# A change to a kernel

A Trainium2 kernel in raw Bass. Each change is traced through the code before it is run; then its result is given, and at the end why.

## The inputs

From the reference program:

~~~python
D_MODEL = 1024
BATCH = 1
SEQ = 256
DEPTH = 2
N_META = 16
BLOCK = 128
SSD_HEADS = 8
SSD_HEAD_DIM = 64
SSD_D = SSD_HEADS * SSD_HEAD_DIM
SSD_GROUPS = 2
SSD_STATE = 64
SSD_CONV = 4
SSD_CONV_DIM = SSD_D + 2 * SSD_GROUPS * SSD_STATE
FOX_HEADS = 4
FOX_HEAD_DIM = 64
FOX_D = FOX_HEADS * FOX_HEAD_DIM
MLA_HEADS = 4
MLA_Q_LORA = 256
MLA_KV_LORA = 128
MLA_NOPE = 64
MLA_ROPE = 32
MLA_V = 64
MLA_D = MLA_HEADS * MLA_V
ROPE_THETA = 10000.0
D_MIX = SSD_D + FOX_D + MLA_D
IN_SIZES = [SSD_D, SSD_CONV_DIM, SSD_HEADS,
            FOX_D, FOX_D, FOX_D, FOX_HEADS,
            MLA_Q_LORA, MLA_KV_LORA, MLA_ROPE]
N_IN = sum(IN_SIZES)
IN_SPLITS = [int(s) for s in np.cumsum(IN_SIZES)[:-1]]
D_FF = 2816
ALPHA = (2 * DEPTH) ** 0.25
BETA = (8 * DEPTH) ** -0.25
EPS = 1e-5
POOL_WIDTH = D_MODEL // 4
FOURIER_WIDTH = D_MODEL // 4
ATTN_WIDTH = D_MODEL // 2
POOL_WINDOWS = (2, 4, 8, 16)
N_POOL_GROUPS = len(POOL_WINDOWS)
POOL_GROUP_DIM = POOL_WIDTH // N_POOL_GROUPS
def setup_inputs(seed=0):
    out = dict(first_inputs(seed))
    for name, value in second_inputs(seed + 1).items():
        if name != "x":
            out[name + "_2"] = value
    return out
def setup_inputs(seed=0):
    import zlib
    import numpy as np
    out = dict(_drawn_inputs(seed))
    spreads = {}
    factors = {'conv_b': 3.887,
     'd_skip': 8.0,
     'ssd_norm_g': 5.646,
     'mla_q_norm_g': 8.0,
     'mla_kv_norm_g': 8.0,
     'lam_k1_2': 5.152,
     'lam_k2_2': 8.0}
    for name, (base, spread) in spreads.items():
        noise = np.random.default_rng([zlib.crc32(name.encode()), seed]).standard_normal(out[name].shape)
        drawn = base * np.exp(spread * noise) if base else spread * noise
        out[name] = __import__('jax').numpy.asarray(drawn.astype(out[name].dtype))
    for name, factor in factors.items():
        out[name] = (out[name] * factor).astype(out[name].dtype)
    return out
~~~

## The kernel

This version passes the check below. Parts that the changes do not touch are left out, as marked.

~~~python
from collections import namedtuple
from contextlib import ExitStack
import numpy as np
import concourse.bass as bass
from concourse import mybir
F32 = mybir.dt.float32
F32R = mybir.dt.float32r
ALU = mybir.AluOpType
ACT = mybir.ActivationFunctionType
AX_X = mybir.AxisListType.X
P = 128
D = 1024
# ... lines 13 to 15 left out
N_META = 16
T1 = SEQ + N_META
# ... lines 18 to 51 left out
QTILES = [(0, N_META), (N_META, P), (N_META + P, P)]
OUT_T = [T1, T2]
Q_FIRST = [0, 1]
RESID_BLOCK = 12
QUERY_BLOCKS = (*FQ, *range(Z0, Z0 + 4))
def first_token(l, i):
    return N_META * Q_FIRST[l] if i in QUERY_BLOCKS else 0
KEYS = [t + n for t, n in QTILES]
S_COL = [0, KEYS[0], KEYS[0] + KEYS[1]]
S_W = sum(KEYS)
PT_K1, PT_META, PT_END1, PT_END2, PT_W = 2 * P, 3 * P, 3 * P + N_META, 3 * P + N_META + 48, 4 * P
# ... lines 63 to 84 left out
for _name, _w in (("ident", 128), ("onesD", 128), ("ones256", 128), ("ones128", 128), ("eps1", 1), ("eps2", 1), ("one", 1),
# ... lines 86 to 94 left out
def shape_constants():
    c = np.zeros((P, CONSTS_W), np.float32)
    def put(name, a, rows=slice(0, P)):
        a = np.asarray(a, np.float64).astype(np.float32)
        c[rows, CC[name]:CC[name] + a.shape[1]] = a
    put("ident", np.eye(P))
# ... lines 101 to 108 left out
    put("rep", np.tile(np.eye(32), (1, 4)), slice(0, 32))
    put("reprot", np.tile(r32, (1, 4)), slice(0, 32))
# ... lines 111 to 117 left out
        for pair in range(4):
            sel[row + pair, pair] = 1.0
        for pair in range(2):
# ... lines 121 to 154 left out
        self.sem, self.per_layer, self.start = sem, per_layer, start
    def at(self, layer, n):
        return layer * self.per_layer + (n + self.start)
def build(nc, hidden0, w_up, w_down, w_in1, w_out1, w_in2, w_out2, prm1, prm2, consts, out):
    with ExitStack() as ctx:
# ... lines 160 to 163 left out
        def signal(name, per_layer, start=0):
            return Signal(sem(name), per_layer, start)
# ... lines 166 to 198 left out
        ps = ctx.enter_context(nc.psum_tensor("ps", [P, 8, 512], F32))
# ... lines 200 to 210 left out
        def con(name, w=128, rows=slice(0, P)):
            return cst[rows, CC[name]:CC[name] + w]
        def par(table, name, k=0, w=1, rows=slice(0, P)):
# ... lines 214 to 252 left out
        ident = con("ident")
# ... lines 254 to 301 left out
        normed = sem("normed")
        out_ready = sem("out_ready")
        h_ready = sem("h_ready")
        h_scaled = sem("h_scaled")
        spread = sem("spread")
        rows_copied = sem("rows_copied")
        xh_ready = sem("xh_ready")
        CREDIT, START = 2, 1
        NH = FOX_HEADS + MLA_HEADS
        PAIRS = NH // 2
        conv_seed = signal("conv_seed", 6)
        conv_done = signal("conv_done", 1)
        xc_ready = signal("xc_ready", 1)
        proj_scaled = signal("proj_scaled", IN1)
        proj_ready = signal("proj_ready", IN1)
        rows_u = signal("rows_u", 1)
        rows_ln = signal("rows_ln", 1)
        rows_ready = signal("rows_ready", 1)
        mla_sq = signal("mla_sq", 1)
        mla_sum = signal("mla_sum", 1)
        mla_ss = signal("mla_ss", 1)
        mla_rstd = signal("mla_rstd", 1)
        cqn_ready = signal("cqn_ready", 1)
        kr_raw = signal("kr_raw", 1)
        kr_ready = signal("kr_ready", 1)
        uq_done = signal("uq_done", 1)
        ukv_done = signal("ukv_done", 1)
        qn_ready = signal("qn_ready", 1)
        kv_ready = signal("kv_ready", 1)
        qrot_done = signal("qrot_done", 1)
        qr_ready = signal("qr_ready", 1)
        vf_t = signal("vf_t", 2)
        vf_ready = signal("vf_ready", 2)
        o_copied = signal("o_copied", 3)
        xs_t = signal("xs_t", 3)
        tok_ready = signal("tok_ready", 3)
        rows_t = signal("rows_t", 1)
        tokrow_ready = signal("tokrow_ready", 1)
        g_ready = signal("g_ready", 1)
        g_masked = signal("g_masked", 1)
        decay = signal("decay", 4)
        ssd_w = signal("ssd_w", 4)
        y_ready = signal("y_ready", 4)
        y_taken = signal("y_taken", 4)
        yz_ready = signal("yz_ready", 4)
        sqy_ready = signal("sqy_ready", 2)
        yss_ready = signal("yss_ready", 1)
        yrstd_ready = signal("yrstd_ready", 1)
        ssd_cat = signal("ssd_cat", 4)
        s_ready = signal("s_ready", PAIRS)
        nm_ready = signal("nm_ready", NH)
        exp_done = signal("exp_done", NH)
# ... lines 354 to 359 stand in the diff
        folded = signal("folded", 1)
        pq_done = signal("pq_done", 1)
        pq_ready = signal("pq_ready", 1)
        uv_done = signal("uv_done", 1)
        cosine_ready = signal("cosine_ready", 1)
        f2_ready = signal("f2_ready", 1)
        f3_done = signal("f3_done", 1)
        a_t = signal("a_t", 1)
        a_tok = signal("a_tok", 1)
        pm_done = signal("pm_done", 1)
        pm_ready = signal("pm_ready", 1)
        py_done = signal("py_done", 1)
        v_t = signal("v_t", ATT_HEADS)
        v_ready = signal("v_ready", ATT_HEADS)
        lam_dot = signal("lam_dot", 1)
        lam_exp = signal("lam_exp", 1)
        s2_ready = signal("s2_ready", ATT_HEADS)
        nm2_ready = signal("nm2_ready", 4 * ATT_HEADS)
        exp2_done = signal("exp2_done", ATT_HEADS)
        a2_ready = signal("a2_ready", ATT_HEADS)
        t2_ready = signal("t2_ready", ATT_HEADS)
        at2_ready = signal("at2_ready", ATT_HEADS)
        o2_ready = signal("o2_ready", ATT_HEADS)
        o2_sq = signal("o2_sq", ATT_HEADS)
        o2_ss = signal("o2_ss", 2)
        o2_rstd = signal("o2_rstd", 3)
        att_cat = signal("att_cat", ATT_HEADS)
        cat2_hi = signal("cat2_hi", KD)
        xc = take(6, T1)
        xtok = take(3, 512)
        tok_cum = take(3, 64)
        tok_dt = take(3, 64)
        vfox = take(3, 256)
        vmla = take(3, 256)
        cqn = take(3, T1)
        qn = take(2, T1)
        qr = take(T1)
        kn = take(2, T1)
        kr = take(T1)
        qraw = take(T1)
        row_u = take(T1)
        row_l = take(T1)
        row_sp = take(T1)
        row_cum = take(T1)
        prob = take(4, S_W)
        ptr = take(2, PT_W)
        rot_t = prob.rearrange("p a w -> p (a w)")[:, 3 * T1:5 * T1].rearrange("p (a t) -> p a t", a=2)
        lat_sq = prob.rearrange("p a w -> p (a w)")[:, 0:3 * T1].rearrange("p (a t) -> p a t", a=3)
        ssd_sq = (silu, prod)
        decays = cst[:, CC_FIRST:CC_FIRST + SSD_HEADS * S_W].rearrange("p (h w) -> p h w", h=SSD_HEADS)
        gmask = cst[:, CC_FIRST + SSD_HEADS * S_W:CC_FIRST + (SSD_HEADS + 2) * S_W].rearrange("p (g w) -> p g w", g=2)
        assert CC_FIRST + (SSD_HEADS + 2) * S_W <= CC_W
# ... lines 412 to 433 left out
        ROWS = slice(ROW0, P)
        head_rows = lambda hh: slice(64 * (hh % 2), 64 * (hh % 2) + 64)
# ... lines 436 to 452 left out
        IN_BANKS, PAIR_BANK, T_BANK = 3, 3, 5
# ... lines 454 to 509 left out
        def _(pe):
            mm = nc.tensor.matmul
            tr = nc.tensor.transpose
# ... lines 513 to 536 left out
            def first_pair(turn, event, bank, T, xs=None, before={}, order=range(KD), ready=x_ready):
                xa, xb = xs or x_of(T)
                pe.wait_ge(lo_done, turn * 4 + 2)
                for n, k in enumerate(order):
# ... lines 541 to 543 left out
                    for u in range(2):
                        high, low = (narrow_at(w, TIGHT, 0, u)[:, k, :] for w in (w_hi, w_lo))
                        last = three(ps[:, bank + u, 0:T], high, low, xa[:, k, 0:T], xb[:, k, 0:T],
# ... lines 547 to 684 left out
            def mixer1(l, turn0, event):
# ... lines 686 to 700 left out
                def rotary_key():
                    pe.wait_ge(proj_ready.sem, proj_ready.at(l, MISC + 1))
                    krope = pj[0:ROPE, MISC, :]
                    mm(ps[:, 3, 0:T1], con("rep", rows=slice(0, ROPE)), krope, start=True, stop=True)
                    mm(ps[:, 4, 0:T1], con("reprot", rows=slice(0, ROPE)), krope, start=True, stop=True)\
                        .then_inc(kr_raw.sem, 1)
                def token_rows():
                    pe.wait_ge(rows_ready.sem, rows_ready.at(l, 1))
                    for i, (t, n) in enumerate(TILES):
                        for r, src in enumerate((row_cum, row_sp)):
                            c = (2 * i + r) * 64
                            last = tr(ps[0:n, 7, c:c + 64], src[ROWS, t:t + n], ident[ROWS, ROWS])
# ... lines 713 to 737 left out
                def token_inputs():
                    pe.wait_ge(xc_ready.sem, xc_ready.at(l, 1))
                    pe.wait_ge(qr_ready.sem, qr_ready.at(l, 1))
                    for i, (t, n) in enumerate(TILES):
                        for c in range(4):
                            last = tr(ps[0:n, X_BANK[i], P * c:P * c + P], xc[:, c, t:t + n], ident)
                        last.then_inc(xs_t.sem, 1)
                def ssd_g():
                    pe.wait_ge(tok_ready.sem, tok_ready.at(l, 2))
                    for i, (t, n) in enumerate(TILES):
                        for g in range(2):
                            rows = slice(64 * g, 64 * g + 64)
                            last = mm(ps[0:n, T_BANK + g, TRI[i]:TRI[i] + TRI_W[i]], xc[rows, 4, t:t + n], xc[rows, 5, t:T1],
                                      start=True, stop=True)
                    last.then_inc(g_ready.sem, 1)
                def ssd_y(c):
# ... lines 754 to 757 left out
                    if c == 2:
                        pe.wait_ge(proj_scaled.sem, proj_scaled.at(l, 18))
                        pe.wait_ge(pt_ready.sem, pt_ready.at(l, 3))
# ... lines 761 to 778 left out
                def fox_values(c):
                    pe.wait_ge(proj_ready.sem, proj_ready.at(l, FV[c] + 1))
                    if c == 0:
                        pe.wait_ge(tok_ready.sem, tok_ready.at(l, 3))
                    else:
                        pe.wait_ge(o_copied.sem, o_copied.at(l, 3))
                    for i, (t, n) in enumerate(TILES):
                        last = tr(ps[0:n, V_BANK, P * i:P * i + P], pj[:, FV[c], t:t + n], ident)
                    last.then_inc(vf_t.sem, 1)
                def att_s(pair):
                    if pair == 0:
                        pe.wait_ge(kr_ready.sem, kr_ready.at(l, 1))
                        pe.wait_ge(qr_ready.sem, qr_ready.at(l, 1))
                    else:
                        pe.wait_ge(nm_ready.sem, nm_ready.at(l, 2 * pair))
                    fox, half = pair % 2 == 1, pair // 2
                    if fox:
                        pe.wait_ge(proj_ready.sem, proj_ready.at(l, FK[half] + 1))
                    heads = (2 * pair, 2 * pair + 1)
                    order = (2, 1, 0)[:3 - Q_FIRST[l]]
                    def dst(i, e):
                        return ps[0:QTILES[i][1], PAIR_BANK + e, S_COL[i]:S_COL[i] + KEYS[i]]
                    for i in order:
                        (t, n), kw = QTILES[i], KEYS[i]
                        for e, n_ in enumerate(heads):
                            hr = head_rows(n_)
                            if fox:
                                q, k = pj[hr, FQ[half], t:t + n], pj[hr, FK[half], 0:kw]
                            else:
                                q, k = qn[hr, half, t:t + n], kn[hr, half, 0:kw]
                            mm(dst(i, e), q, k, start=i == 2, stop=False)
                    for i in order[::-1]:
                        (t, n), kw = QTILES[i], KEYS[i]
                        for e, n_ in enumerate(heads):
                            if not fox:
                                r0 = ROPE * (2 * half + e)
                                q, k = qr[r0:r0 + ROPE, t:t + n], kr[r0:r0 + ROPE, 0:kw]
                            else:
                                rr = slice(ROW_GROUP[e], ROW_GROUP[e] + 32)
                                c0 = P * (4 + half)
                                q, k = con("sel", 6 * P)[rr, c0:c0 + n], row_cum[rr, 0:kw]
                            last = mm(dst(i, e), q, k, start=False, stop=i == 2)
                    last.then_inc(s_ready.sem, 1)
                def att_t(pair):
                    pe.wait_ge(p_ready.sem, p_ready.at(l, pair + 1))
                    if pair == 0:
                        pe.wait_ge(g_masked.sem, g_masked.at(l, 1))
                    else:
                        pe.wait_ge(pt_ready.sem, pt_ready.at(l, pair))
                    ends = slice(64, P)
                    c1, c2 = S_COL[1], S_COL[2]
                    for e in range(2):
                        bank, p = T_BANK + e, prob[:, (2 * pair + e) % 4, :]
# ... lines 832 to 846 stand in the diff
                        pe.wait_ge(o_copied.sem, o_copied.at(l, pair))
                    else:
                        pe.wait_ge(vf_ready.sem, vf_ready.at(l, 2))
                    v, half = vfox if pair % 2 else vmla, pair // 2
                    heads = [(ps[64 * e:64 * e + 64, O_BANK[pair], :], ptr[:, e, :],
                              slice(HD * (2 * half + e), HD * (2 * half + e) + HD)) for e in range(2)]
                    t1, t2 = QTILES[1][0], QTILES[2][0]
                    for o, p, hd in heads:
                        mm(o[:, t1:T1], v[:, 0, hd], p[:, 0:2 * P], start=True, stop=False)
                    for o, p, hd in heads:
                        mm(o[:, t2:T1], v[:, 1, hd], p[:, PT_K1:PT_K1 + P], start=False, stop=False)
                    for o, p, hd in heads:
                        mm(o[:, t2 - N_META:t2], v[0:N_META, 1, hd], p[0:N_META, PT_END1 + 48:PT_END1 + 64],
                           start=False, stop=False)
                    for o, p, hd in heads:
                        last = mm(o[:, T1 - N_META:T1], v[0:N_META, 2, hd], p[0:N_META, PT_W - N_META:PT_W],
                                  start=False, stop=True)
                    if Q_FIRST[l] == 0:
                        for o, p, hd in heads:
                            last = mm(o[:, 0:N_META], v[0:N_META, 0, hd], p[0:N_META, PT_META:PT_END1], start=True, stop=True)
                    last.then_inc(o_ready.sem, 1)
                first_pair(turn0, event, 0, N1, None,
                           {3: lambda: mean(l * 3, T1), 5: lambda: level_variance(l * 3, T1)})
                blocks(2, 4)
                rotary_key()
                latent_sums()
                block(5)
                token_rows()
                block(6)
                up_queries()
                block(7)
                block(8)
                up_keys_values()
                block(9)
                block(10)
                rotate_queries()
                block(11)
                att_s(0)
                block(12)
                att_s(1)
                block(13)
                token_inputs()
                block(14)
                ssd_g()
                att_s(2)
                block(15)
                att_t(0)
                fox_values(0)
                block(16)
                att_o(0)
                att_t(1)
                att_s(3)
# ... lines 899 to 910 left out
            def mixer2(l, turn0, event, norm):
# ... lines 912 to 922 left out
                def token_sums():
                    pe.wait_ge(pq_ready.sem, pq_ready.at(l, 1))
                    for e, (name, bank) in enumerate((("cs", 6), ("ss", 7))):
                        for b in range(2):
                            last = mm(ps[:, bank, HALF * b:HALF * (b + 1)], pq[:, 2 * e + b, :], con(name, HALF),
# ... lines 928 to 937 left out
                def a_transposes():
                    pe.wait_ge(proj2_ready.sem, proj2_ready.at(l, IN2))
                    pe.wait_ge(v_ready.sem, v_ready.at(l, ATT_HEADS))
                    for b in range(2):
                        for i in range(2):
                            c = 256 * b + P * i
                            last = tr(ps[:, 7, c:c + P], pj[:, A0 + b, P * i:P * i + P], ident)
# ... lines 945 to 973 left out
                def v_transposes(hh):
# ... lines 975 to 977 left out
                    for i in range(2):
                        c = 256 * (hh % 2) + P * i
                        last = tr(ps[:, 7, c:c + P], pj[:, V[hh], P * i:P * i + P], ident)
                    last.then_inc(v_t.sem, 1)
                def att_t(hh):
# ... lines 983 to 985 left out
                    for i in range(2):
                        for k in range(2):
                            c = 256 * k + P * i
                            last = tr(ps[:, T2_BANK, c:c + P], attn[:, hh % 2, i, P * k:P * k + P], ident)
# ... lines 990 to 1084 left out
        def _(act):
            fn = nc.scalar.activation
            def hi_unit(j, u, width, place=TIGHT):
                if width == W_NARROW:
                    fn(narrow_at(w_hi, place, j, u), narrow_raw(j, u), ACT.Copy).then_inc(hi_done, 1)
                else:
                    c = slice(u * width, (u + 1) * width)
                    fn(w_hi[:, j, c], raw[:, j, c], ACT.Copy).then_inc(hi_done, 1)
# ... lines 1093 to 1112 left out
            def first_cast(it, j, T):
                act.wait_ge(first_products, it * 2 + j + 1)
                f = slice(it * 2 + j, it * 2 + j + 1)
                src = pj[:, j:j + 1, 0:T] if it == 0 else prod[:, j:j + 1, 0:T]
                fn(hid_of(T)[0][:, f, 0:T], src, ACT.Copy).then_inc(first_casts, 1)
# ... lines 1118 to 1204 left out
            def plain_columns(gain, bias, T):
                plain_hi, _ = plain_of(T)
                for n, name in enumerate((bias, gain)):
                    fn(plain_hi[:, :, T + n:T + n + 1], plain_par(name, 0, KD).rearrange("p (k a) -> p k a", a=1), ACT.Copy)
# ... lines 1209 to 1246 left out
            def level_norm(norm, next_turn, T):
                act.wait_ge(mean_ready, norm + 1)
                fn(neg_mean[:, 0:T], ps[:, 6, 0:T], ACT.Copy, scale=-1.0)
# ... lines 1250 to 1255 left out
            def level_up(q, turn0, level, T):
# ... lines 1257 to 1260 left out
                def pair(it, j, width):
# ... lines 1262 to 1271 left out
                    f = slice(f, f + 1) if isinstance(f, int) else bass.ds(f, 1)
                    fn(hid_of(T)[0][:, f, 0:T], prod[:, j:j + 1, 0:T], ACT.Copy).then_inc(cast_done, 1)
# ... lines 1274 to 1283 left out
            def before_mixer_down(turn0, norm, T):
                for m in range(KD):
                    last = m == KD - 1
                    split_next(turn0 + m // 2, m % 2, W_NARROW if last else W_WIDE)
                    if last:
                        for n, name in enumerate(("ln1b", "ln1g")):
                            fn(x_hi[:, :, T + n:T + n + 1], par(P1, name, 0, KD).rearrange("p (k a) -> p k a", a=1), ACT.Copy)
# ... lines 1291 to 1297 left out
            def crossing_norm(norm, next_turn, T):
                act.wait_ge(mean_ready, norm + 1)
                fn(neg_mean[:, 0:T], ps[:, 6, 0:T], ACT.Copy, scale=-1.0).then_inc(mean_negated, 1)
# ... lines 1301 to 1356 left out
            def mixer1(l, turn0):
                def weights(unit):
                    hi_next(turn0 * 4 + unit, BESIDE_274 if unit < IN1 else TIGHT)
# ... lines 1360 to 1366 left out
                    act.drain()
                    fn(row_l[ROWS, :], row_l[ROWS, :], ACT.Exp, scale=-1.0)
                    fn(acoef[ROWS, :], par(P1, "alog", rows=ROWS), ACT.Exp)
                    act.drain()
                    fn(row_l[ROWS, :], row_l[ROWS, :], ACT.Ln, bias=con("one", 1, ROWS)).then_inc(rows_ln.sem, 1)
                def latent_squares():
                    act.drain()
                    fn(lat_sq, pj[:, CKV:CKV + 3, :], ACT.Square).then_inc(mla_sq.sem, 1)
                def latent_rstd():
                    act.wait_ge(mla_ss.sem, mla_ss.at(l, 1))
                    fn(std[:, :, :], ps[:, 5:7, 0:T1], ACT.Ln, bias=con("eps1", 1))
                    act.drain()
                    fn(std[:, :, :], std[:, :, :], ACT.Exp, scale=-0.5).then_inc(mla_rstd.sem, 1)
                def seed(c):
                    act.drain()
                    fn(xc[:, c, :], pj[:, XBC0 + c, :], ACT.Identity, bias=par(P1, "convb", c),
                       scale=par(P1, "convw", CONV * c + CONV - 1)).then_inc(conv_seed.sem, 1)
                def queries():
                    act.wait_ge(uq_done.sem, uq_done.at(l, 1))
                    m0 = first_token(l, FQ[0])
                    fn(qn[:, :, m0:T1], ps[:, 5:7, m0:T1], ACT.Copy)
                    fn(qraw[:, m0:T1], ps[:, 7, m0:T1], ACT.Copy).then_inc(qn_ready.sem, 1)
                def silus():
                    act.drain()
                    act.wait_ge(conv_done.sem, conv_done.at(l, 1))
                    fn(xc, xc, ACT.Silu).then_inc(xc_ready.sem, 1)
                    load_log_exp()
                def gates():
                    for i in range(Z0, Z0 + 4):
                        act.wait_ge(proj_scaled.sem, proj_scaled.at(l, i + 1))
                        kept_tokens = pj[:, i, first_token(l, i):T1]
                        fn(kept_tokens, kept_tokens, ACT.Silu, bias=wblk[:, i:i + 1]).then_inc(proj_ready.sem, 1)
                    load_log_exp()
                def decay_pair(pair):
                    if pair == 0:
                        act.wait_ge(tokrow_ready.sem, tokrow_ready.at(l, 1))
                        act.wait_ge(spread, (l + 1) * 16 * len(TILES))
                    for e in range(2):
                        for i, (t, n) in enumerate(TILES):
                            d = decays[0:n, 2 * pair + e, TRI[i]:TRI[i] + TRI_W[i]]
                            fn(d, d, ACT.Relu, bias=tok_cum[0:n, i, 32 * e + pair:32 * e + pair + 1], scale=-1.0)
                    act.drain()
                    both = decays[:, 2 * pair:2 * pair + 2, :]
                    fn(both, both, ACT.Exp, scale=-1.0).then_inc(decay.sem, 1)
                def exps(n_):
                    act.wait_ge(nm_ready.sem, nm_ready.at(l, n_ + 1))
                    s = n_ % 4
                    for i, (t, n) in list(enumerate(QTILES))[Q_FIRST[l]:]:
                        p = prob[0:n, s, S_COL[i]:S_COL[i] + KEYS[i]]
                        last = fn(p, p, ACT.Exp, bias=nmax1[0:n, s, i:i + 1], scale=-1.0, accum_out=asum1[0:n, s, i:i + 1])
                    last.then_inc(exp_done.sem, 1)
                def pt_copy(pair):
# ... lines 1419 to 1427 stand in the diff
                    else:
                        act.wait_ge(o_ready.sem, o_ready.at(l, pair + 1))
                    T = OUT_T[l]
                    src = cqn[:, pair, T1 - T:T1] if pair < 3 else ps[:, O_BANK[pair], T1 - T:T1]
                    fn(cat1(T)[0][:, O_SLOT[pair], 0:T], src, ACT.Copy).then_inc(cat_hi.sem, 1)
                def ssd_squares(g):
                    act.wait_ge(yz_ready.sem, yz_ready.at(l, 2 * g + 2))
                    fn(ssd_sq[g][:], xc[:, 2 * g:2 * g + 2, :], ACT.Square).then_inc(sqy_ready.sem, 1)
                def ssd_rstd():
                    act.wait_ge(yss_ready.sem, yss_ready.at(l, 1))
                    for g in range(2):
                        fn(std[:, g, :], ps[:, YSS_BANK[g], 0:T1], ACT.Ln, bias=con("eps1", 1))
                    act.drain()
                    fn(std[:, :, :], std[:, :, :], ACT.Exp, scale=-0.5).then_inc(yrstd_ready.sem, 1)
                def residual(*chunks):
                    for k in chunks:
                        act.wait_ge(h_scaled, l * KD + (k + 1))
                        fn(h[:, k, :], h[:, k, :], ACT.Identity, scale=par(P1, "ln1g", k), bias=par(P1, "ln1b", k))\
                            .then_inc(h_ready, 1)
                def ssd_high(c):
                    act.wait_ge(ssd_cat.sem, ssd_cat.at(l, c + 1))
                    fn(cat1(OUT_T[l])[0][:, SSD_SLOT + c, 0:OUT_T[l]], pj[:, c, T1 - OUT_T[l]:T1], ACT.Copy).then_inc(cat_hi.sem, 1)
                weights(4)
                bias(0)
                bias(1)
                weights(5)
                bias(2)
                rows()
                weights(6)
                bias(3)
                latent_squares()
                weights(7)
                bias(4)
                seed(0)
                latent_rstd()
                weights(8)
                bias(5)
                seed(1)
                weights(9)
                bias(6)
                seed(2)
                queries()
                weights(10)
                bias(7)
                seed(3)
                weights(11)
                bias(8)
                seed(4)
                decay_pair(0)
                weights(12)
                bias(9)
                seed(5)
# ... lines 1480 to 1528 left out
            def mixer2(l, turn0):
                def weights(unit):
                    turn, j, u = turn0 + unit // 4, (unit // 2) % 2, unit % 2
                    act.wait_ge(raw_landed[j], turn * 16 + 16)
                    act.wait_ge(unit_used, turn0 * 4 + (unit - 3 + START))
                    hi_unit(j, u, W_NARROW)
                def halves(bank):
                    return ps[:, bank, :].rearrange("p (a t) -> p a t", a=2)
# ... lines 1537 to 1539 left out
                def f_tokens():
                    act.wait_ge(pq_done.sem, pq_done.at(l, 1))
                    fn(first_row, ps[:, 6, 510:512], ACT.Copy)
                    fn(pq, ps[:, 5, :].rearrange("p (e d) -> p e d", e=4), ACT.Copy).then_inc(pq_ready.sem, 1)
# ... lines 1544 to 1549 left out
                def fourier_high():
                    act.wait_ge(f3_done.sem, f3_done.at(l, 1))
                    fn(cat_hi2[:, 2:4, :], halves(6), ACT.Copy).then_inc(cat2_hi.sem, 2)
                def a_tokens():
                    act.wait_ge(a_t.sem, a_t.at(l, 1))
                    fn(atok, halves(7), ACT.Copy).then_inc(a_tok.sem, 1)
                def window_means():
                    act.wait_ge(pm_done.sem, pm_done.at(l, 1))
                    fn(poolm, halves(5), ACT.Copy).then_inc(pm_ready.sem, 1)
# ... lines 1559 to 1570 left out
                def v_tokens(hh):
                    act.wait_ge(v_t.sem, v_t.at(l, hh + 1))
                    c = 256 * (hh % 2)
                    fn(vtok[:, :, P * hh:P * hh + P], ps[:, 7, c:c + 256].rearrange("p (i d) -> p i d", i=2), ACT.Copy)\
                        .then_inc(v_ready.sem, 1)
                def at_copy(hh):
# ... lines 1577 to 1579 left out
                    fn(attn_t[:, hh % 2, :, :], halves(T2_BANK), ACT.Copy).then_inc(at2_ready.sem, 1)
# ... lines 1581 to 1591 left out
                def att_high(hh):
                    act.wait_ge(att_cat.sem, att_cat.at(l, hh + 1))
                    fn(cat_hi2[:, 4 + hh, :], pj[:, Q[hh], 0:T2], ACT.Copy).then_inc(cat2_hi.sem, 1)
# ... lines 1595 to 1640 left out
            def opening(landed, k0, k1, done, pieces):
                act.wait_ge(landed, 16)
                for u in range(2):
                    fn(first_part(w_hi, u, k0, k1), first_part(raw, u, k0, k1), ACT.Copy).then_inc(done, 1)
                for i in pieces:
                    act.wait_ge(h_in[i], 16)
                    for k in range(*H_PIECES[i]):
                        fn(x1_hi[:, k, 0:T1], h[:, k, :], ACT.Copy).then_inc(xh_first, 1)
# ... lines 1649 to 1695 left out
        def _(dve):
# ... lines 1697 to 1700 left out
            def lo_unit(turn, j, u, width, place=TIGHT):
# ... lines 1702 to 1704 left out
                else:
                    c = slice(u * width, (u + 1) * width)
# ... lines 1707 to 1712 left out
            def up(q, turn0, T, *last_waits, crossing=False, place=TIGHT):
# ... lines 1714 to 1728 left out
                def low_product(it, j):
                    f = slice(it * 2 + j, it * 2 + j + 1)
# ... lines 1731 to 1733 left out
                def give(it, j):
# ... lines 1735 to 1739 left out
                    f = slice(f, f + 1) if isinstance(f, int) else bass.ds(f, 1)
# ... lines 1741 to 1792 left out
            def resid(alpha, m, bank, T):
                c = slice(m, m + 1) if isinstance(m, int) else bass.ds(m, 1)
                dst = h[:, c, T1 - T:T1]
                v.scalar_tensor_tensor(out=dst, in0=dst, scalar=alpha, in1=ps[:, bank:bank + 1, 0:T],
                                       op0=ALU.mult, op1=ALU.add).then_inc(resid_ready, 1)
            def plain_columns(level, gain, bias, T):
                plain_hi, plain_lo = plain_of(T)
                dve.wait_ge(plain_high_done, level * KD + 1)
                for n, name in enumerate((bias, gain)):
                    c = slice(T + n, T + n + 1)
# ... lines 1803 to 1860 left out
            def level_up(q, turn0, level, T):
                ha, hb = hid_of(T)
                def pair(it, j, width):
# ... lines 1864 to 1890 left out
                    f = slice(f, f + 1) if isinstance(f, int) else bass.ds(f, 1)
# ... lines 1892 to 1943 left out
            def before_mixer_down(l, turn0, T, gains=None, offsets=None):
                for m in range(KD):
# ... lines 1946 to 1955 left out
                    if last:
                        dve.wait_ge(xh_ready, l * KD + 1)
                        for n, name in enumerate(("ln1b", "ln1g")):
                            col = slice(T + n, T + n + 1)
# ... lines 1960 to 2051 left out
            def mixer1(l, turn0):
# ... lines 2053 to 2072 left out
                def rotate(dst, plain, bank, ready, m):
                    v.tensor_tensor(rot_t[:, 0, m:T1], plain[:, m:T1], con("cos", T1)[:, m:T1], ALU.mult)
                    v.tensor_tensor(rot_t[:, 1, m:T1], ps[:, bank, m:T1], con("sin", T1)[:, m:T1], ALU.mult)
# ... lines 2076 to 2123 left out
                def weights(unit):
                    lo_next(turn0 * 4 + unit, BESIDE_274 if unit < IN1 else TIGHT)
                def masked_g():
                    dve.wait_ge(g_ready.sem, g_ready.at(l, 1))
                    full, rest = slice(0, TRI[2]), slice(TRI[2], S_W)
                    tri = con("tri", S_W)
                    for g in range(2):
                        v.tensor_tensor(gmask[:, g, full], ps[:, T_BANK + g, full], tri[:, full], ALU.mult)
                        last = v.tensor_tensor(gmask[0:16, g, rest], ps[0:16, T_BANK + g, rest], tri[0:16, rest], ALU.mult)
                    last.then_inc(g_masked.sem, 1)
                    dve.drain()
                def ssd_weights(pair):
                    dve.wait_ge(decay.sem, decay.at(l, pair + 1))
                    g = pair // 2
                    full, rest = slice(0, TRI[2]), slice(TRI[2], S_W)
                    heads = slice(2 * pair, 2 * pair + 2)
                    v.tensor_tensor(decays[:, heads, full], decays[:, heads, full],
                                    gmask[:, g:g + 1, full].broadcast_to([P, 2, TRI[2]]), ALU.mult)
                    v.tensor_tensor(decays[0:16, heads, rest], decays[0:16, heads, rest],
                                    gmask[0:16, g:g + 1, rest].broadcast_to([16, 2, 16]), ALU.mult).then_inc(ssd_w.sem, 1)
                def skip(c):
                    dve.wait_ge(y_ready.sem, y_ready.at(l, c + 1))
                    v.scalar_tensor_tensor(out=xc[:, c, :], in0=xc[:, c, :], scalar=par(P1, "dskip", c),
                                           in1=ps[:, Y_BANK[c], 0:T1], op0=ALU.mult, op1=ALU.add).then_inc(y_taken.sem, 1)
                def gate(c):
                    dve.drain()
                    dve.wait_ge(proj_ready.sem, proj_ready.at(l, Z0 + 4))
                    m = first_token(l, Z0)
                    v.tensor_tensor(xc[:, c, m:T1], xc[:, c, m:T1], pj[:, Z0 + c, m:T1], ALU.mult).then_inc(yz_ready.sem, 1)
                def fox_values(c):
                    dve.wait_ge(vf_t.sem, vf_t.at(l, c + 1))
                    v.tensor_copy(vfox[:, 0:2, P * c:P * c + P], ps[:, V_BANK, 0:2 * P].rearrange("p (a b) -> p a b", a=2))
                    v.tensor_copy(vfox[0:16, 2, P * c:P * c + P], ps[0:16, V_BANK, 2 * P:3 * P]).then_inc(vf_ready.sem, 1)
                def output(pair):
                    dve.wait_ge(o_ready.sem, o_ready.at(l, pair + 1))
                    v.tensor_copy(cqn[:, pair, :], ps[:, O_BANK[pair], 0:T1]).then_inc(o_copied.sem, 1)
                def maxima(n_):
                    dve.wait_ge(s_ready.sem, s_ready.at(l, n_ // 2 + 1))
                    if n_ >= 4:
                        dve.wait_ge(t_ready.sem, t_ready.at(l, n_ // 2 - 1))
                    s = n_ % 4
                    for i, (t, n) in list(enumerate(QTILES))[Q_FIRST[l]:]:
                        c = slice(S_COL[i], S_COL[i] + KEYS[i])
                        last = v.tensor_tensor_reduce(out=prob[0:n, s, c], in0=ps[0:n, PAIR_BANK + n_ % 2, c],
                                                      in1=con("after", S_W)[0:n, c],
                                                      scale=-(FOX_SCALE if n_ // 2 % 2 else MLA_SCALE), scalar=3.0e38,
                                                      op0=ALU.add, op1=ALU.min, accum_out=nmax1[0:n, s, i:i + 1])
                    last.then_inc(nm_ready.sem, 1)
                def normalise(n_):
                    dve.wait_ge(exp_done.sem, exp_done.at(l, n_ + 1))
                    s = n_ % 4
                    v.reciprocal(rsum1[:, s, 0:3], asum1[:, s, 0:3])
                    dve.drain()
                    for i, (t, n) in list(enumerate(QTILES))[Q_FIRST[l]:]:
                        p = prob[0:n, s, S_COL[i]:S_COL[i] + KEYS[i]]
# ... lines 2179 to 2184 stand in the diff
                    src = cqn[:, pair, T1 - T:T1] if pair < 3 else ps[:, O_BANK[pair], T1 - T:T1]
                    v.tensor_tensor(cat1(T)[1][:, k, 0:T], src, cat1(T)[0][:, k, 0:T].bitcast(F32), ALU.subtract).then_inc(x_ready, 1)
                def ssd_low(c):
                    dve.wait_ge(cat_hi.sem, cat_hi.at(l, SSD_SLOT + c + 1))
                    T, k = OUT_T[l], SSD_SLOT + c
                    v.tensor_tensor(cat1(T)[1][:, k, 0:T], pj[:, c, T1 - T:T1], cat1(T)[0][:, k, 0:T].bitcast(F32), ALU.subtract)\
                        .then_inc(x_ready, 1)
                def ssd_norm(c):
                    v.scalar_tensor_tensor(out=pj[:, c, :], in0=xc[:, c, :], scalar=par(P1, "ssdg", c),
                                           in1=std[:, c // 2, :], op0=ALU.mult, op1=ALU.mult).then_inc(ssd_cat.sem, 1)
                scale(0)
                scale(1)
                weights(4)
                row_arguments()
                scale(2)
                weights(5)
                scale(3)
                weights(6)
                row_sums()
                scale(4)
                weights(7)
                rotary_key()
                scale(5)
                latents()
                token_rows()
                weights(8)
                convolution(0)
                scale(6)
                convolution(1)
                weights(9)
                scale(7)
                convolution(2)
                weights(10)
                scale(8)
                weights(11)
                convolution(3)
                keys_values()
                scale(9)
                weights(12)
                convolution(4)
                scale(10)
                rotary_queries()
                weights(13)
                convolution(5)
                scale(11)
                maxima(0)
                maxima(1)
                weights(14)
                scale(12)
                weights(15)
                maxima(2)
                maxima(3)
                scale(13)
                token_inputs(0)
                token_inputs(1)
                token_inputs(2)
                weights(16)
                normalise(0)
                normalise(1)
                scale(14)
                weights(17)
                masked_g()
                normalise(2)
                normalise(3)
                scale(15)
                weights(18)
                fox_values(0)
                maxima(4)
                maxima(5)
                scale(16)
                weights(19)
                output(0)
                maxima(6)
                maxima(7)
                normalise(4)
                normalise(5)
                scale(17)
                weights(20)
                output(1)
                for pair in range(4):
                    ssd_weights(pair)
                scale(18)
                weights(21)
                output(2)
                skip(0)
                skip(1)
                gate(0)
                skip(2)
                gate(1)
                skip(3)
                gate(2)
                gate(3)
                normalise(6)
                normalise(7)
                scale(19)
                o_low(0)
# ... lines 2281 to 2286 stand in the diff
                ssd_low(0)
                ssd_norm(2)
# ... lines 2289 to 2297 stand in the diff
                    v.tensor_tensor(prod[:, 0, 0:128], par(P2, "lamq", 0, 128), par(P2, "lamk", 0, 128), ALU.mult)
                    dve.drain()
                    v.reduce_sum(lam_s, prod[:, 0, 0:128].rearrange("p (a b) -> p a b", a=2), AX_X)\
                        .then_inc(lam_dot.sem, 1)
                    v.tensor_scalar(g_lam, par(P2, "headg", 0, 4), par(P2, "onemlam"), None, ALU.mult)
                def lambda_sum():
                    dve.wait_ge(lam_exp.sem, lam_exp.at(l, 1))
                    v.tensor_scalar(neg_lam, lam_e[:, 1:2], lam_e[:, 0:1], par(P2, "laminit"), ALU.subtract, ALU.subtract)
                def mirrored_sums():
                    dve.wait_ge(cosine_ready.sem, cosine_ready.at(l, 1))
                    sine = ps[:, 7, 0:2 * HALF].rearrange("p (a s) -> p a s", a=2)
                    v.tensor_tensor(y4[:, :, 0:HALF], cosine, sine, ALU.add)
                    v.tensor_tensor(y4[:, :, T2 - 1:HALF - 1:-1], cosine[:, :, 1:HALF - 1], sine[:, :, 1:HALF - 1], ALU.subtract)\
                        .then_inc(f2_ready.sem, 1)
                def fourier_low():
                    dve.wait_ge(cat2_hi.sem, cat2_hi.at(l, 2))
                    v.tensor_tensor(cat_lo2[:, 2:4, :], ps[:, 6, :].rearrange("p (a t) -> p a t", a=2),
                                    cat_hi2[:, 2:4, :].bitcast(F32), ALU.subtract).then_inc(x_ready, 2)
                def pool_low():
                    dve.wait_ge(cat2_hi.sem, cat2_hi.at(l, KD))
                    for b in range(2):
                        v.scalar_tensor_tensor(out=cat_lo2[:, b, :], in0=ps[:, 1, 256 * b:256 * b + T2],
                                               scalar=par(P2, "pscale", b), in1=cat_hi2[:, b, :].bitcast(F32),
                                               op0=ALU.mult, op1=ALU.subtract).then_inc(x_ready, 1)
                def maxima(hh):
                    dve.drain()
                    dve.wait_ge(s2_ready.sem, s2_ready.at(l, hh + 1))
                    s = hh % 2
                    for j in range(2):
                        for i in range(2):
                            c = 2 * j + i
                            v.tensor_tensor_reduce(out=prob2[:, s, c, :], in0=ps[:, S2_BANK + j, 256 * i:256 * i + T2],
                                                   in1=alibi[:, hh, i, :], scale=-ATT_SCALE, scalar=3.0e38,
                                                   op0=ALU.add, op1=ALU.min, accum_out=nmax[:, s, c:c + 1])\
                                .then_inc(nm2_ready.sem, 1)
                def difference(hh):
                    dve.wait_ge(exp2_done.sem, exp2_done.at(l, hh + 1))
                    if hh >= 2:
                        dve.wait_ge(t2_ready.sem, t2_ready.at(l, hh - 1))
                    s = hh % 2
                    v.reciprocal(rsum[:, s, :], asum[:, s, :])
                    dve.drain()
                    v.tensor_scalar(rlam[:, s, :], rsum[:, s, 2:4], neg_lam, None, ALU.mult)
                    for i in range(2):
                        v.tensor_scalar(prob2[:, s, i, :], prob2[:, s, i, :], rsum[:, s, i:i + 1], None, ALU.mult)
                    dve.drain()
                    for i in range(2):
                        last = v.scalar_tensor_tensor(out=attn[:, s, i, :], in0=prob2[:, s, 2 + i, :],
                                                      scalar=rlam[:, s, i:i + 1], in1=prob2[:, s, i, :],
                                                      op0=ALU.mult, op1=ALU.add)
                    last.then_inc(a2_ready.sem, 1)
# ... lines 2349 to 2362 left out
                def weights(unit):
                    lo_unit(turn0 + unit // 4, (unit // 2) % 2, unit % 2, W_NARROW)
# ... lines 2365 to 2617 left out
        last = l == DEPTH - 1
# ... lines 2619 to 2661 left out
~~~

## The check

Each version is built for the chip and then run in the instruction-level simulator with its race detector on. The run must end, and the outputs must be finite and agree with the reference within bounds. A version can fail by a data race, a semaphore race, a deadlock, NaN or inf, wrong values, a read of memory that it has not written, or a refusal by the build. The simulator fills memory that was never written with NaN and refuses most reads of bytes that still belong to an earlier tile.

## Change 1, to the kernel above

~~~diff
--- before.py
+++ after.py
@@ -354,6 +354,7 @@
         p_ready = signal("p_ready", PAIRS)
         t_ready = signal("t_ready", PAIRS)
         pt_ready = signal("pt_ready", PAIRS)
+        pt_ends_ready = signal("pt_ends_ready", 1)
         o_ready = signal("o_ready", PAIRS)
         cat_hi = signal("cat_hi", KD)
         proj2_ready = signal("proj2_ready", IN2)
@@ -832,15 +833,19 @@
                         tr(ps[:, bank, 0:P], p[:, c1:c1 + P], ident)
                         tr(ps[:, bank, P:2 * P], p[:, c2:c2 + P], ident)
                         tr(ps[:, bank, PT_K1:PT_K1 + P], p[:, c2 + P:c2 + 2 * P], ident)
+                    if Q_FIRST[l] == 0:
+                        for e in range(2):
+                            bank, p = T_BANK + e, prob[:, (2 * pair + e) % 4, :]
+                            tr(ps[0:N_META, bank, PT_META:PT_END1], p[0:N_META, 0:N_META], ident[0:N_META, 0:N_META])
                     for e in range(2):
                         bank, p = T_BANK + e, prob[:, (2 * pair + e) % 4, :]
-                        if Q_FIRST[l] == 0:
-                            tr(ps[0:N_META, bank, PT_META:PT_END1], p[0:N_META, 0:N_META], ident[0:N_META, 0:N_META])
                         tr(ps[0:N_META, bank, PT_END2:PT_W], p[ends, c2 + 2 * P:S_W], ident[ends, ends])
                         last = tr(ps[0:N_META, bank, PT_END1:PT_END1 + 64], p[ends, c1 + P:c2], ident[ends, ends])
                     last.then_inc(t_ready.sem, 1)
                 def att_o(pair):
                     pe.wait_ge(pt_ready.sem, pt_ready.at(l, pair + 1))
+                    if pair == 3:
+                        pe.wait_ge(pt_ends_ready.sem, pt_ends_ready.at(l, 1))
                     if pair == 0:
                         pe.wait_ge(vf_ready.sem, vf_ready.at(l, 1))
                     elif pair < 3:
@@ -1419,9 +1424,11 @@
                     act.wait_ge(t_ready.sem, t_ready.at(l, pair + 1))
                     if pair > 0:
                         act.wait_ge(o_ready.sem, o_ready.at(l, pair))
-                    fn(ptr[:, :, 0:PT_META], ps[:, T_BANK:T_BANK + 2, 0:PT_META], ACT.Copy)
+                    last = fn(ptr[:, :, 0:PT_META], ps[:, T_BANK:T_BANK + 2, 0:PT_META], ACT.Copy)
                     c = slice(PT_META if Q_FIRST[l] == 0 else PT_END1, PT_W)
-                    fn(ptr[0:N_META, :, c], ps[0:N_META, T_BANK:T_BANK + 2, c], ACT.Copy).then_inc(pt_ready.sem, 1)
+                    if pair < 3:
+                        last = fn(ptr[0:N_META, :, c], ps[0:N_META, T_BANK:T_BANK + 2, c], ACT.Copy)
+                    last.then_inc(pt_ready.sem, 1)
                 def o_high(pair):
                     if pair < 3:
                         act.wait_ge(o_copied.sem, o_copied.at(l, pair + 1))
@@ -2179,6 +2186,11 @@
                         last = v.tensor_scalar(p, p, rsum1[0:n, s, i:i + 1], None, ALU.mult)
                     if n_ % 2 == 1:
                         last.then_inc(p_ready.sem, 1)
+                def last_pt_ends():
+                    dve.wait_ge(t_ready.sem, t_ready.at(l, 4))
+                    dve.wait_ge(o_ready.sem, o_ready.at(l, 3))
+                    c = slice(PT_META if Q_FIRST[l] == 0 else PT_END1, PT_W)
+                    v.tensor_copy(ptr[0:N_META, :, c], ps[0:N_META, T_BANK:T_BANK + 2, c]).then_inc(pt_ends_ready.sem, 1)
                 def o_low(pair):
                     dve.wait_ge(cat_hi.sem, cat_hi.at(l, O_SLOT[pair] + 1))
                     T, k = OUT_T[l], O_SLOT[pair]
@@ -2281,6 +2293,7 @@
                 o_low(1)
                 o_low(2)
                 fox_values(1)
+                last_pt_ends()
                 dve.wait_ge(yrstd_ready.sem, yrstd_ready.at(l, 1))
                 ssd_norm(0)
                 ssd_norm(1)
@@ -2289,9 +2302,9 @@
                 ssd_low(1)
                 ssd_norm(3)
                 ssd_low(2)
-                weights(22)
                 ssd_low(3)
                 o_low(3)
+                weights(22)
                 weights(23)
             def mixer2(l, turn0):
                 def lambda_dots():
~~~

### Trace

1. The diff, hunk by hunk.
   - New signal `pt_ends_ready`, one per layer.
   - PE `att_t`: the N_META transposes for both e move into their own loop, before the PT_END transposes (banks 5 and 6).
   - PE `att_o(3)`: an extra wait on `pt_ends_ready`.
   - ACT `pt_copy`: for pair 3 only the columns 0:PT_META copy remains, and it increments `pt_ready`.
   - DVE: new `last_pt_ends`, which copies rows 0:16 of banks 5 and 6 into `ptr`.
   - DVE: the call sits after `fox_values(1)`.
   - DVE: `weights(22)` moves below `ssd_low(3)` and `o_low(3)`.

2. Signal arithmetic. `at(l, 1)` gives l*1+1+0: 1 in layer 0 and 2 if mixer1 runs again. `last_pt_ends` increments once per call and DVE is the only incrementer. The wait at 1 can be met by that one increment only. `pt_ready` still gets one increment per pair: for pair 3, `last` is the first `fn`, so four per layer remain. The counts agree.

3. Transpose order. PT_META=384, PT_END1=400, PT_END2=448, PT_W=512. The PT_END2 write covers 448..511, and the PT_END1 write covers 400..463. Columns 448..463 are written twice, so order matters: does END1 still come second? Within each e the two lines keep their order, and the Trainium skill (TensorE page) states that matmuls start and complete in program order. The meta columns 384..399 overlap neither. `last` is the END1 transpose for e=1, the last issued, so `t_ready` covers every write. With Q_FIRST=1 the new loop is skipped and `c` starts at 400, so no unwritten column is copied.

4. Row tiles in one bank. The meta transpose reads rows 0..15, the ends transpose rows 64..127. Previously meta and ends for one bank were adjacent. Now the sequence is meta bank 5, meta bank 6, ends bank 5, so the row-tile change on bank 5 has one more instruction between. The move brings them no closer.

5. Who writes `ptr` before `att_o(3)` reads it? Columns 0:384 come from ACT, guarded by `pt_ready` 4. Rows 0:16 of columns 384..511 come from DVE, guarded by the new wait. The reads of `p[0:N_META, PT_END1+48:...]`, `PT_W-N_META:PT_W` and `PT_META:PT_END1` lie in that range, so both producers are waited for.

6. Could DVE overwrite `ptr` while `att_o(2)` reads, or collide with the ACT write of `pt_copy(2)`? `dve.wait_ge(o_ready.sem, o_ready.at(l, 3))` follows the last matmul of `att_o(2)`, which itself followed `pt_ready` 3. Both older accesses are finished. The concurrent ACT write of pair 3 covers columns 0:384, disjoint from DVE's. A later `pt_copy(0)` waits for a `t_ready` that PE signals after `att_o(3)`, hence after the DVE write.

7. Operand legality. `tensor_copy` takes one PSUM input, two banks as a free dimension, 16 partitions from 0, with output in SBUF at partition 0. VectorE reads PSUM, and no second PSUM tensor is involved.

8. Deadlock at the new DVE place. It needs `t_ready` 4, so `att_t(3)`, so `p_ready` 4 from `normalise(7)`, issued earlier on DVE, and `pt_ready` 3 from ACT. It needs `o_ready` 3, already required by `output(2)` earlier. `att_o(3)` also needs `vf_ready` 2, from `fox_values(1)` immediately before. The printed dependencies are all issued earlier. The tail of PE's order (lines 899 to 910) is left out, so its place relative to the yss sums is not traceable.

9. `weights(22)` now comes after `o_low(3)`, which waits for `cat_hi` from `o_high(3)`, which waits for `o_ready` 4, produced by `att_o(3)`. Does `att_o(3)` need unit 22's low half? N_IN=2476 gives 20 blocks of 128 columns, so units 0..19 are the input projection and unit 22 belongs to the output projection, which consumes the concatenation. No printed line makes `att_o(3)` need unit 22. `lo_next` still runs 22 then 23 in order, so increments keep their order.

10. PSUM reads during pair 3. ACT waits `t_ready` 4 and `o_ready` 3, then executes `fn(ptr[:, :, 0:PT_META], ps[:, T_BANK:T_BANK + 2, 0:PT_META], ACT.Copy)`: banks 5 and 6, partitions 0..127. DVE waits `t_ready` 4 and `o_ready` 3, then reads `ps[0:N_META, T_BANK:T_BANK + 2, c]`: banks 5 and 6, partitions 0..15. Is one ordered behind the other? ACT's wait list names no DVE signal at or after `last_pt_ends`, and DVE's names no `pt_ready` 4. `pt_ready` 4 and `pt_ends_ready` meet only on PE at `att_o(3)`. The two accesses are therefore unordered.

11. Do disjoint columns or two reads excuse this? The Trainium skill's PSUM page says no: every pairing of two different engines on one bank and 32-partition quadrant raises `PSUM_COLLISION`, ScalarE read with VectorE read included, also at disjoint columns. Quadrant 0 of banks 5 and 6 is in both footprints. In the old form both copies were on ACT, so one queue kept them apart. Other handoffs of one bank between ACT and DVE are ordered, as in `o_high(3)` then `o_low(3)` through `cat_hi`.

12. Reuse of banks 5 and 6 after pair 3: any PE write placed after `att_o(3)` is ordered behind both readers. A write placed earlier that relied only on `pt_ready` 4 would lie in the omitted lines, so nothing is claimed.

13. Weighing. Signals, `ptr` coverage, transpose order and printed waits hold. The fault found is the unordered pair of reads by ACT and DVE on banks 5 and 6, quadrant 0. Both are released by the same two semaphores and nothing printed orders them, so a bank conflict report is the expected first failure. The remaining doubt is whether the detector counts two reads at different columns.

Verdict before the run: it fails with a data race (chance of passing: 22 in 100).

### Result

The version failed with a data race.

~~~text
PsumBankConflict: PSUM bank conflict (core 0): Activation READ(ps) and the earlier DVE READ(ps) both use PSUM bank 5, partitions 0-31, and nothing orders them: the earlier instruction is DVE instruction #437 and engine Activation is only synchronized with DVE instructions through #431.
Prior Instruction I-12733 : DVE TensorCopy wait:S[o_ready]>=3 out=[dt.float32@scratch_50_set+11008:[[12048, 16], [512, 2], [1, 128]]] in=[dt.float32@ps_set+2944:[[4096, 16], [512, 2], [1, 128]]]  update:S[pt_ends_ready]++1
Current Instruction I-10072 : ACT Activation wait:S[o_ready]>=3 out=[dt.float32@scratch_50_set+10624:[[12048, 128], [512, 2], [1, 384]]] in=[dt.float32@ps_set+2560:[[4096, 128], [512, 2], [1, 384]], 0, 1, 0] func=ActivationFunctionType.Copy  update:S[pt_ready]++1
~~~

## Trying a fix

Step 10 found this fault, and step 11 its rule. The earlier access is DVE #437, the `last_pt_ends` copy; the current one is ACT's `pt_copy(3)`, synchronized with DVE only through #431. Both read bank 5, partitions 0-31. Waiting for `pt_ready` 4 on DVE supplies the missing order.

~~~diff
--- before.py
+++ after.py
@@ -2189,4 +2189,5 @@
                 def last_pt_ends():
                     dve.wait_ge(t_ready.sem, t_ready.at(l, 4))
+                    dve.wait_ge(pt_ready.sem, pt_ready.at(l, 4))
                     dve.wait_ge(o_ready.sem, o_ready.at(l, 3))
                     c = slice(PT_META if Q_FIRST[l] == 0 else PT_END1, PT_W)
~~~

The fourth `pt_ready` increment sits on ACT's copy, so DVE reads banks 5 and 6 only after it. No count changes. ACT's copy knows DVE only through #431, before #437, so the new wait should close no cycle. The offloaded copy remains. The main risk is an omitted PE write to these banks, before `att_o(3)`, that relies on `pt_ready` alone, or a wait upset by the moved `weights(22)`. Chance of passing: 80 in 100.

The patched version passed the check.

The run confirms that the wait on `pt_ready` 4 cures the fault in the check and that neither feared risk, both resting on left-out lines, came true there; the patched version was not run on a chip. ACT's copy and DVE's copy of pair 3 can no longer overlap, though DVE still takes the end columns. The `t_ready` 4 and `o_ready` 3 waits in `last_pt_ends` are now implied. The moved `weights(22)` was not tested alone.

## Why change 1 failed

The Trainium skill's PSUM page decides it: two engines on one bank and quadrant at the same time collide, even when both only read and their columns are disjoint. In the passing kernel both copies ran on ACT's queue, which kept them apart.

On a chip the page says colliding reads raise an error and mostly return wrong data, so harm is real if they overlap; not run.

The trace in hindsight. The forecast before the run was right, and for the real cause: steps 10 and 11 decided it and hold. The column bounds 384, 400, 448 and 512, the twice-written 448 to 463, and the 2476 columns of the input projection in 20 blocks hold too. Step 13's doubt whether two reads at different columns count is settled by the message: they do. Step 9 on unit 22, and step 8 on the end of PE's order, rested partly on left-out lines. The patched version keeps the new DVE order and passed, which shows no deadlock there in the simulator.

To carry over. When one of two copies out of the same PSUM banks moves from ScalarE to VectorE, check that one copy is ordered after the other, by a wait or a chain of waits, wherever they share a bank and quadrant; a common producer semaphore, disjoint columns and a later join on TensorE do not order two reads of one bank and quadrant.
